# A change to a kernel

A Trainium2 kernel in raw Bass. Each change is traced through the code before it is run; then its result is given, and at the end why.

## The inputs

From the reference program:

~~~python
D_MODEL = 1024
BATCH = 1
SEQ = 512
DEPTH = 2
HEAD_DIM = 64
SWA_Q_HEADS = 8
SWA_KV_HEADS = 2
SWA_GROUP = SWA_Q_HEADS // SWA_KV_HEADS
SWA_WINDOW = 128
MOBA_HEADS = 8
MOBA_BLOCK = 256
MOBA_TOPK = 3
MOBA_Q_CHUNK = 128
HGRN_HEADS = 8
HGRN_DK = D_MODEL // HGRN_HEADS
HGRN_DV = D_MODEL // HGRN_HEADS
HGRN_WIDTH = HGRN_HEADS * HGRN_DK
HGRN_CHUNK = 64
D_FF = 2816
N_EVEN = (DEPTH + 1) // 2
N_ODD = DEPTH // 2
DEEPNORM_ALPHA = (2 * DEPTH) ** 0.25
DEEPNORM_BETA = (8 * DEPTH) ** -0.25
FFN_RES_WEIGHT = 0.5
LN_EPS = 1e-5
RMS_EPS = 1e-6
ATTN_SCALE = HEAD_DIM ** -0.5
SWA_Q_W = SWA_Q_HEADS * HEAD_DIM
SWA_KV_W = SWA_KV_HEADS * HEAD_DIM
MOBA_W = MOBA_HEADS * HEAD_DIM
EVEN_SPLITS = (SWA_Q_W, SWA_Q_W + SWA_KV_W, SWA_Q_W + 2 * SWA_KV_W,
               SWA_Q_W + 2 * SWA_KV_W + MOBA_W, SWA_Q_W + 2 * SWA_KV_W + 2 * MOBA_W)
EVEN_IN_WIDTH = SWA_Q_W + 2 * SWA_KV_W + 3 * MOBA_W
EVEN_OUT_WIDTH = SWA_Q_W + MOBA_W
_drawn_inputs = setup_inputs
def setup_inputs(seed: int = 0) -> dict:
    key = jax.random.key(seed)
    ks = jax.random.split(key, 13)
    f32 = jnp.float32
    def nrm(k, shape, scale):
        return jax.random.normal(k, shape, f32) * scale
    return {
        "x": nrm(ks[0], (BATCH, SEQ, D_MODEL), 1.0),
        "ffn_w1": nrm(ks[1], (DEPTH, 2, D_MODEL, D_FF), D_MODEL ** -0.5),
        "ffn_w3": nrm(ks[2], (DEPTH, 2, D_MODEL, D_FF), D_MODEL ** -0.5),
        "ffn_w2": nrm(ks[3], (DEPTH, 2, D_FF, D_MODEL), D_FF ** -0.5 * DEEPNORM_BETA),
        "ln_g": 1.0 + nrm(ks[4], (DEPTH, 3, D_MODEL), 0.02),
        "ln_b": nrm(ks[5], (DEPTH, 3, D_MODEL), 0.02),
        "attn_w_in": nrm(ks[6], (N_EVEN, D_MODEL, EVEN_IN_WIDTH), D_MODEL ** -0.5),
        "attn_sinks": nrm(ks[7], (N_EVEN, SWA_Q_HEADS), 1.0),
        "attn_w_out": nrm(ks[8], (N_EVEN, EVEN_OUT_WIDTH, D_MODEL), EVEN_OUT_WIDTH ** -0.5 * DEEPNORM_BETA),
        "hgrn_w_in": nrm(ks[9], (N_ODD, D_MODEL, 4 * HGRN_WIDTH), D_MODEL ** -0.5),
        "hgrn_norm_g": 1.0 + nrm(ks[10], (N_ODD, HGRN_DV), 0.02),
        "hgrn_w_out": nrm(ks[11], (N_ODD, HGRN_WIDTH, D_MODEL), HGRN_WIDTH ** -0.5 * DEEPNORM_BETA),
        "hgrn_lower_bounds": nrm(ks[12], (DEPTH, HGRN_WIDTH), 0.1),
    }
def setup_inputs(seed=0):
    import zlib
    import numpy as np
    out = dict(_drawn_inputs(seed))
    spreads = {}
    factors = {'attn_sinks': 8.0, 'hgrn_norm_g': 23.349, 'hgrn_lower_bounds': 8.0}
    for name, (base, spread) in spreads.items():
        noise = np.random.default_rng([zlib.crc32(name.encode()), seed]).standard_normal(out[name].shape)
        drawn = base * np.exp(spread * noise) if base else spread * noise
        out[name] = __import__('jax').numpy.asarray(drawn.astype(out[name].dtype))
    for name, factor in factors.items():
        out[name] = (out[name] * factor).astype(out[name].dtype)
    return out
~~~

## The kernel

This version passes the check below. Parts that the changes do not touch are left out, as marked.

~~~python
import numpy as np
import concourse.bass as bass
from concourse import mybir
from contextlib import ExitStack
F32 = mybir.dt.float32
F32R = mybir.dt.float32r
ALU = mybir.AluOpType
ACT = mybir.ActivationFunctionType
AX = mybir.AxisListType
P = 128
D = 1024
T = 512
DFF = 2816
NT = T // P
DC = D // P
GW = 256
NG = DFF // GW
SLAB = 2048
RING = 3
HALF = D // 2
# ... lines 21 to 27 left out
HALF_CHUNK = 64
FREE_AT_START = 4
HD = 64
# ... lines 31 to 34 left out
PHASES = [("ffn", (0, 0), (0, 0), 0.5), ("attn", 0, (0, 1), 1.0), ("ffn", (0, 1), (0, 2), 0.5),
          ("ffn", (1, 0), (1, 0), 0.5), ("hgrn", 0, (1, 1), 1.0), ("ffn", (1, 1), (1, 2), 0.5)]
# ... lines 37 to 39 left out
SIZES = {"ffn": (FFN_RING, 2, 3), "attn": (13, 4, 4), "hgrn": (20, 4, 4)}
PRODUCTS = ["P1", "P2", "P6", "P5", "P7", "P3", "P4"]
# ... lines 42 to 44 left out
RIGHT_USER = {RIGHT[name]: name for name in RIGHT}
RIGHT_HALF = {RIGHT[name]: i % 2 for i, name in enumerate(PRODUCTS)}
# ... lines 47 to 51 left out
ADDED = {"P1": 0, "P2": 2, "P6": 4, "P5": 6, "P7": 10, "P3": 14, "P4": 16}
N_ADDED = 18
def layout(phases):
    out, s, k, h = [], 0, 0, 0
    for ph in phases:
        out.append((s, k, h))
# ... lines 58 to 71 stand in the diff
def mixer_slabs(kind):
    first, between = MIXER_SLABS[kind]
    return first + [x for names in between for x in names] + [("down", 3)]
def mixer_blocks(kind):
    return 2 * sum(name != "down" for name, _ in mixer_slabs(kind))
def blocks_until(kind, name, group):
    slabs = mixer_slabs(kind)
    return 2 * sum(x[0] != "down" for x in slabs[:slabs.index((name, group)) + 1])
def held_quarter(kind, step):
    return step[0] == "quarter" and step[2] == 3 and step[1] == len(mixer_slabs(kind)) - 2
def mixer_schedule(kind):
    quarters = iter([("quarter", s, c) for s in range(2, len(mixer_slabs(kind)) - 1) for c in range(4)])
# ... lines 84 to 86 left out
    if kind == "attn":
        for u in range(3):
            steps += [("scores", u)] + ([("norm_probs", u - 1)] if u else []) + fill(1)
        for u in range(UNITS[4]):
            steps.append(("turn_probs", u))
            if u + 3 < UNITS[4]:
                steps.append(("scores", u + 3))
            if u + 2 < UNITS[4]:
                steps.append(("norm_probs", u + 2))
            steps += fill(FILLS[u][0])
            steps += [("values", u)] + fill(FILLS[u][1])
        return steps + fill(2)
    for g in range(4):
        own = [("level", g, a) for a in range(0 if g == 0 else 2, 8)] + [("turn_keys", g), ("updates", g)]
        n = 4 * len(MIXER_SLABS[kind][1][g]) - 4
        for at, step in enumerate(own):
            steps += [step] + fill(n * (at + 1) // len(own) - n * at // len(own))
        steps.append(("outputs", g))
        if g < 3:
            steps.append(("level", g + 1, 0))
        steps += fill(1) + [("norm", g)] + fill(1)
        if g < 3:
# ... lines 109 to 120 stand in the diff
def attention_unit(u):
    if u < UNITS[2]:
        return u // 2, SWA_UNITS[u % 2], u % 2, u % 2 == 1
    v = u - UNITS[2]
    return 4 + v // 3, MOBA_UNITS[v % 3], v % 3, v % 3 == 2
def unit_blocks(u):
# ... lines 127 to 129 left out
def build_trunk(nc, x_in, w1, w3, w2, ln_g, ln_b, aw_in, sinks, aw_out, hw_in, hnorm, hw_out, lbs_in, out,
                phases=None):
    phases = PHASES if phases is None else phases
# ... lines 133 to 135 left out
    slot_of, spare_slot, free = {}, {}, [0, 1, 2]
    for n, ph in enumerate(phases):
        s0 = bases[n][0]
        if ph[0] == "ffn":
            spare_slot[n] = free[2]
            for i in range(FFN_RING):
                slot_of[s0 + i] = free[i] if i < RING else free[1 - i % 2] if i < UPS else free[(i + 1 - UPS) % RING - 2]
# ... lines 143 to 147 left out
    before = [[p[0] for p in phases[:n] if p[0] != "ffn"] for n in range(len(phases))]
    block_base = [sum(mixer_blocks(kind) for kind in kinds) for kinds in before]
    out_base = [8 * kinds.count("hgrn") for kinds in before]
    with ExitStack() as ctx:
# ... lines 152 to 155 left out
        raw = sb("raw", [P, RING, SLAB])
        w_hi = sb("w_hi", [P, RING, SLAB], F32R)
        w_lo = sb("w_lo", [P, RING, SLAB], F32R)
        x = sb("x", [P, NT, D])
        xt_hi = sb("xt_hi", [P, DC, T], F32R)
        xt_lo = sb("xt_lo", [P, DC, T], F32R)
# ... lines 162 to 218 left out
        values = cut(2, NT, GW)
        out_gate = cut(2, NT, GW)
# ... lines 221 to 257 left out
        raw_landed = [sem(f"raw_landed{i}") for i in range(RING)]
        hi_ready = sem("hi_ready")
        lo_ready = sem("lo_ready")
# ... lines 261 to 296 left out
        proj_done = sem("proj_done")
        proj_kept = sem("proj_kept")
# ... lines 299 to 337 left out
        raw_free, w_free, raw_loads = {}, {}, {}
        last_raw, last_w, n_loads = {}, {}, [0] * RING
        for n, ph in enumerate(phases):
            s0, f = bases[n][0], ffn_index[n]
            names = mixer_slabs(ph[0]) if ph[0] != "ffn" else [None] * FFN_RING
            blocks, downs = block_base[n], bases[n][1]
            for i, name in enumerate(names):
                s, slot = s0 + i, slot_of[s0 + i]
                if name is None and i == UPS:
# ... lines 347 to 353 stand in the diff
                    g = min(i // 2, NG - 1)
                    last_w[slot] = (up3_done if i % 2 or i > UPS else up1_done, 2 * (NG * f + g) + 2)
                elif name is None and i == UPS + 2:
                    last_w[slot] = first_down_of_two, f + 1
                    downs += 1
                elif name is None or name[0] == "down":
                    last_w[slot] = y_done, 8 * (downs + 1) + 4 * (name == ("down", 2))
# ... lines 361 to 367 stand in the diff
                return [part[:].rearrange("p j t -> p (j t)")[:, k * T:(k + 1) * T].rearrange("p (j t) -> p j t", j=2)
                        for part in (h_hi, h_lo)]
            return a_hi[:, k - 2], a_lo[:, k - 2]
        def left_source(name):
            first, second = slice(0, T // 2), slice(T // 2, T)
            return {"A11": hid[:, :, first], "A21": hid[:, :, second], "A12": hid_odd[:, :, first],
                    "A22": hid_odd[:, :, second], "S1": left_sum1[:], "S2": hid[:, :, first],
                    "S3": hid[:, :, second], "S4": hid_odd[:, :, first]}[name]
        def right_parts(n, name):
            cols = slice(RIGHT_HALF[name] * SLAB // 2, (RIGHT_HALF[name] + 1) * SLAB // 2)
            return [part[:, spare_slot[n], cols].rearrange("p (c n) -> p c n", c=2) for part in (w_hi, w_lo)]
        def right_source(n, name):
# ... lines 380 to 382 left out
            slab = raw_odd[:] if slab else raw[:, spare_slot[n]]
            return slab.rearrange("p (c n) -> p c n", c=2)[:, :, half * HALF:(half + 1) * HALF]
        def right_free(f, p, name):
            at = PRODUCTS.index(RIGHT_USER[name])
            if at >= 2:
                return product_done, product_count(f, p, PRODUCTS[at - 2])
            if p:
                return product_done, product_count(f, p - 1, ("P4", "P3")[at])
# ... lines 391 to 393 left out
            return 2 * s + j if s < 2 else j
        block = ctx.enter_context(nc.Block())
        @block.sync
        def _(sp):
            def load_slab(s, src):
                if raw_free[s]:
# ... lines 400 to 405 stand in the diff
                else:
                    sp.wait_ge(lo_ready, bases[n][0] + 3)
                sp.dma_start(raw[:, spare_slot[n], :].rearrange("p (c n) -> p c n", n=D), src).then_inc(even_landed, 16)
            def load_odd(n, f, p, src):
                if p:
                    sp.wait_ge(right_lo_ready, right_count(f, p - 1, "T4"))
                elif n:
                    sp.wait_ge(ln_done, NT * n)
                sp.dma_start(raw_odd[:].rearrange("p (c n) -> p c n", n=D), src).then_inc(odd_landed, 16)
            def load_params(n):
                l, k = phases[n][2]
                if n:
                    sp.wait_ge(ln_done, NT * n)
                sp.dma_start(lng[:], ln_g[l, k:k + 1, :].broadcast_to([P, D])).then_inc(par_loaded[0], 16)
                sp.dma_start(lnb[:], ln_b[l, k:k + 1, :].broadcast_to([P, D])).then_inc(par_loaded[1], 16)
            def up_slab(w, g):
                return w[:, g * GW:(g + 1) * GW].rearrange("(c p) n -> p c n", p=P)
            def down_slab(w, g):
                return w[g * GW:(g + 1) * GW, :].rearrange("(c p) n -> p c n", p=P)
            def load_x(t):
                sp.dma_start(x[:, t, :], x_in[0, t * P:(t + 1) * P, :]).then_inc(x_loaded[t], 16)
            def load_x_half(t, half, landed):
                cols = slice(half * HALF, (half + 1) * HALF)
                sp.dma_start(x[:, t, cols], x_in[0, t * P:(t + 1) * P, cols]).then_inc(landed, 16)
            def load_first_half(half, src, landed):
                dst = raw[:, 0, half * SLAB // 2:(half + 1) * SLAB // 2]
                sp.dma_start(dst.rearrange("p (c n) -> p c n", n=GW),
                             src[:, half * DC // 2:(half + 1) * DC // 2, :]).then_inc(landed, 16)
            def load_small():
                sp.dma_start(sink_b[:], sinks[0:1, :].broadcast_to([P, 8])).then_inc(small_loaded, 16)
                sp.dma_start(norm_col[:], hnorm.rearrange("o p -> p o")).then_inc(small_loaded, 16)
                sp.dma_start(lb_rows[:], lbs_in.rearrange("l (h k) -> (l h) k", k=P)).then_inc(small_loaded, 16)
            for t in range(2):
                load_x_half(t, 0, x_half_loaded[t])
            for n, (kind, wi, _, _) in enumerate(phases):
# ... lines 441 to 471 left out
                            load_slab(s0 + 4 * p + 9, up_slab(b, 2 * p + 4))
                            load_odd(n, fi, p + 1, down_slab(c, 2 * p + 3))
                    for i, src in enumerate((down_slab(c, NG - 3), up_slab(b, NG - 1), down_slab(c, NG - 2),
                                             down_slab(c, NG - 1))):
                        load_slab(s0 + UPS + i, src)
                else:
# ... lines 478 to 483 stand in the diff
                                   "kb": moba + 512 + (g - 2) * GW, "vb": moba + 1024 + (g - 2) * GW}
                            src = down_slab(aw_out[0], g) if name == "down" else \
                                aw_in[0][:, col[name]:col[name] + GW].rearrange("(c p) n -> p c n", p=P)
                        else:
                            src = down_slab(hw_out[0], g) if name == "down" else \
                                hw_in[0][:, HGRN_PART[name] * D + g * GW:HGRN_PART[name] * D + (g + 1) * GW]\
                                .rearrange("(c p) n -> p c n", p=P)
                        load_slab(s0 + s, src)
            for t in range(NT - 1):
                sp.wait_ge(ln_done, NT * last_phase + t + 1)
                sp.dma_start(out[0, t * P:(t + 1) * P, :], x[:, t, :]).then_inc(out_stored, 16)
            for half in range(2):
                cols = slice(half * HALF, (half + 1) * HALF)
                sp.wait_ge(ln_done, NT * last_phase + NT + half)
                sp.dma_start(out[0, (NT - 1) * P:T, cols], x[:, NT - 1, cols]).then_inc(out_stored, 16)
            sp.wait_ge(out_stored, 16 * (NT + 1))
        @block.gpsimd
        def _(pool):
# ... lines 502 to 521 left out
            def attention_tables():
                for table, tiles in [(dist_swa, SWA_UNITS[0] + SWA_UNITS[1])] + list(zip(dist_moba, MOBA_UNITS)):
                    at = 0
# ... lines 525 to 534 left out
            def low(s):
                pool.wait_ge(hi_ready, s + 1)
                for part in range(4):
                    cols = slice(part * SLAB // 4, (part + 1) * SLAB // 4)
                    op = pool.tensor_tensor(w_lo[:, slot_of[s], cols], raw[:, slot_of[s], cols],
                                            w_hi[:, slot_of[s], cols].bitcast(F32), ALU.subtract)
                op.then_inc(lo_ready, 1)
# ... lines 542 to 551 left out
            pool.wait_ge(lo_ready, 2)
            low(2)
            for n, (kind, _, _, _) in enumerate(phases):
                s0 = bases[n][0]
                if kind == "ffn":
                    for j in range(RING, FFN_RING):
# ... lines 558 to 563 left out
                        norm_powers(n, tiles)
                        if n == last_phase and j == 0:
                            shift(n, tiles)
                else:
                    slabs, plan = mixer_slabs(kind), mixer_schedule(kind)
                    if kind == "attn":
# ... lines 570 to 576 stand in the diff
                            pool.tensor_tensor(rms[:], rms_in[:], neghalf[:], ALU.pow).then_inc(rms_ready, 1)
                        for s in split_at.get(at, ()):
                            if s <= len(slabs) and s0 + s < n_slabs:
                                low(s0 + s)
                    for j, tiles in ((0, (0, 1)), (1, (2, 3)), (2, ())):
                        if j and n < last_phase:
                            pool.wait_ge(ln_done, NT * n + 2 * j)
                            low(s0 + len(slabs) + j)
                        norm_powers(n, tiles)
        @block.scalar
        def _(act):
            def high(s):
                act.wait_ge(raw_landed[slot_of[s]], raw_loads[s])
                if w_free[s]:
                    act.wait_ge(*w_free[s])
                act.activation(w_hi[:, slot_of[s], :], raw[:, slot_of[s], :], ACT.Copy).then_inc(hi_ready, 1)
            def turn_high(turn, t):
                for b in range(2):
                    act.wait_ge(turn_done, 8 * turn + 2 * t + b + 1)
                    act.activation(xt_hi[:, 4 * b:4 * b + 4, t * P:(t + 1) * P],
                                   bank[4 + 2 * (t % 2) + b].rearrange("p (c n) -> p c n", n=P),
                                   ACT.Copy).then_inc(xt_hi_done, 1)
            def gates(G):
                for j in range(2):
# ... lines 601 to 603 left out
                    act.activation(gate[:, j, :], bank[j][:], ACT.Silu).then_inc(gate_done, 1)
            def left_high(f, p, name):
# ... lines 606 to 611 left out
                act.activation(left_parts(name)[0], left_source(name), ACT.Copy).then_inc(left_hi_ready, 1)
            def right_high(n, f, p, name):
# ... lines 614 to 618 left out
                act.activation(right_parts(n, name)[0], right_source(n, name), ACT.Copy).then_inc(right_hi_ready, 1)
            def hid_high(src, G, used, count):
                for j in range(2):
                    act.wait_ge(hid_done, 2 * G + j + 1)
                    act.wait_ge(used, count)
                    act.activation(h_hi[:, j, :], src[:, j, :], ACT.Copy).then_inc(h_hi_done, 1)
# ... lines 625 to 630 left out
            def first_turn_high(b):
                for t in range(2):
                    act.wait_ge(turn_done, 2 * b + t + 1)
                    act.activation(xt_hi[:, 4 * b:4 * b + 4, t * P:(t + 1) * P],
                                   bank[4 + 2 * t + b].rearrange("p (c n) -> p c n", n=P),
                                   ACT.Copy).then_inc(xt_hi_done, 1)
            first_turn_high(0)
            act.wait_ge(raw_half_landed, 16)
            act.activation(w_hi[:, 0, 0:SLAB // 2], raw[:, 0, 0:SLAB // 2], ACT.Copy).then_inc(hi_half_ready, 1)
            first_turn_high(1)
            act.wait_ge(raw_landed[0], 16)
            act.activation(w_hi[:, 0, SLAB // 2:SLAB], raw[:, 0, SLAB // 2:SLAB], ACT.Copy).then_inc(hi_ready, 1)
# ... lines 643 to 647 left out
            act.activation(lb_t[:].rearrange("p l h -> p (l h)"), bank[4][:, 0:16], ACT.Copy).then_inc(lb_exp, 1)
            act.wait_ge(set_up, 2)
            act.activation(lb_e[:], lb_t[:], ACT.Exp).then_inc(lb_exp, 1)
            def keep_block(kind, slabs, s, j, block):
                name, g = slabs[s]
                src = bank[proj_bank(s, j)]
                two_tiles = src.rearrange("p (t n) -> p t n", n=GW)
                act.wait_ge(proj_done, block + 1)
                if name == "q" and kind == "attn":
                    op = act.activation(q_t[:, g % 2, j, :], src, ACT.Copy, scale=SCALE)
                elif name == "kv" and j == 0:
                    act.activation(k_swa[0:HD, 0, :], src[0:HD, :], ACT.Copy).then_inc(kv_halves, 1)
                    op = act.activation(k_swa[HD:P, 1, :], src[HD:P, :], ACT.Copy)
                elif name == "kv":
                    op = act.activation(v_swa, src.rearrange("p (t n) -> p t n", n=P), ACT.Copy)
                elif name == "kb":
                    op = act.activation(k_moba[:, g % 2, j, :], src, ACT.Copy)
                elif name == "vb":
                    op = act.activation(v_moba[g % 2][:, 2 * j:2 * j + 2, :], two_tiles, ACT.Copy)
                elif name == "f":
                    if g:
                        act.wait_ge(keys_ready, 2 * (g - 1) + j + 1)
                    act.activation(sig_pos[:, j, :], src, ACT.Sigmoid)
# ... lines 671 to 680 stand in the diff
                    act.dma_start(k_swa[HD:P, 0, :], k_swa[0:HD, 0, :]).then_inc(kv_copied[0], 16)
                    act.wait_ge(proj_kept, block + 1)
                    act.dma_start(k_swa[0:HD, 1, :], k_swa[HD:P, 1, :]).then_inc(kv_copied[1], 16)
            def exponentials(u):
                pair, tiles, _, _ = attention_unit(u)
                act.wait_ge(neg_max_ready, u + 1)
                at = 0
                for i in range(2):
                    head = 2 * pair + i
                    for n_, (tile, keys) in enumerate(tiles):
                        part = probs[u % 3][:, at:at + len(keys) * P]
# ... lines 692 to 694 left out
                        at += len(keys) * P
# ... lines 696 to 699 left out
            def probs_first_bank(u):
                act.wait_ge(probs_turned, u + 1)
                act.activation(probs_t[:, u % 2, 0:4 * P], bank[4], ACT.Copy).then_inc(probs_t_act, 1)
            def pair_out_high(pair, K0):
                g, j = divmod(pair, 2)
                act.wait_ge(pair_done, pair + 1)
                src, dst = bank[6 + j], (odd_hi if g % 2 else h_hi)[:, j, :]
                if g == 3:
                    src, dst = src.rearrange("p (c n) -> p c n", c=2), last_h(xt_hi, j)
                elif g == 2:
                    act.wait_ge(y_done, 8 * (K0 + 1))
                act.activation(dst, src, ACT.Copy).then_inc(h_hi_done, 1)
            def turned_out_high(outs, K, last):
                if not outs:
                    act.wait_ge(small_loaded, 48)
                for j in range(2):
                    act.wait_ge(out_turned, outs + j + 1)
                    src, dst = bank[4 + j], h_hi[:, j, :]
                    if last:
                        src, dst = src.rearrange("p (c n) -> p c n", c=2), last_h(xt_hi, j)
                    elif K:
                        act.wait_ge(y_done, 8 * K)
                    act.activation(dst, src, ACT.Copy, scale=norm_col[:]).then_inc(h_hi_done, 1)
            for n, (kind, _, _, _) in enumerate(phases):
                s0, K0, H0 = bases[n]
                if kind == "ffn":
# ... lines 726 to 765 left out
                    for j in range(2):
                        act.wait_ge(hid_done, 2 * (G0 + NG))
                        act.activation(last_h(xt_hi, j), hid[:, j, :].rearrange("p (c n) -> p c n", c=2),
                                       ACT.Copy).then_inc(h_hi_done, 1)
                    if n < last_phase:
                        high(s0 + FFN_RING)
                        high(s0 + FFN_RING + 1)
                else:
                    slabs, plan = mixer_slabs(kind), mixer_schedule(kind)
                    block, outs = block_base[n], out_base[n]
                    for s in range(2):
                        for j in range(2):
# ... lines 778 to 784 stand in the diff
                            if name != "down" and step[2] % 2 == 1:
                                keep_block(kind, slabs, step[1], step[2] // 2, block)
                                block += 1
                        elif step[0] == "scores":
                            exponentials(step[1])
                        elif step[0] == "turn_probs":
                            probs_first_bank(step[1])
                        elif step[0] == "values" and attention_unit(step[1])[3]:
                            pair_out_high(attention_unit(step[1])[0], K0)
                        elif step[0] == "turn_keys":
                            for h in range(2):
                                act.wait_ge(keys_turned, 2 * step[1] + h + 1)
                                act.activation(keys_tok[:, h, :], bank[4 + h], ACT.Copy).then_inc(keys_tok_ready, 1)
                        elif step[0] == "outputs":
# ... lines 799 to 803 left out
                        elif step[0] == "turn_out":
# ... lines 805 to 810 left out
            for t in range(2):
                act.wait_ge(centred, NT * last_phase + t + 1)
                act.wait_ge(rstd_ready, NT * last_phase + t + 1)
                act.activation(x[:, t, :], x[:, t, :], ACT.Copy, scale=rstd[:, t:t + 1]).then_inc(scaled, 1)
        @block.vector
        def _(dve):
            def turn_low(turn, t):
                for b in range(2):
                    dve.wait_ge(xt_hi_done, 8 * turn + 2 * t + b + 1)
                    part = (slice(None), slice(4 * b, 4 * b + 4), slice(t * P, (t + 1) * P))
                    dve.tensor_tensor(xt_lo[part], bank[4 + 2 * (t % 2) + b].rearrange("p (c n) -> p c n", n=P),
                                      xt_hi[part].bitcast(F32), ALU.subtract).then_inc(xt_lo_done, 1)
            def hiddens(G):
                dst = (hid, hid_odd)[G % NG % 2]
                for j in range(2):
                    dve.wait_ge(gate_done, 2 * G + j + 1)
                    dve.wait_ge(up3_done, 2 * G + j + 1)
                    dve.tensor_tensor(dst[:, j, :], bank[2 + j][:], gate[:, j, :], ALU.mult).then_inc(hid_done, 1)
# ... lines 829 to 880 left out
            def combine_kept(f):
                def add(dst, src):
                    dve.tensor_tensor(dst, dst, src, ALU.add).then_inc(kept_combined, 1)
# ... lines 884 to 942 left out
            def norm_probs(u):
# ... lines 944 to 953 left out
                at = 0
# ... lines 955 to 967 left out
            def decays_and_keys(g, j, first_block):
                head = 2 * g + j
                dve.wait_ge(proj_kept, first_block + blocks_until("hgrn", "f", g) - 1 + j)
# ... lines 971 to 974 left out
            def level(g, a):
                q_, k_, par = qp[:, g % 2], ks[:, g % 2], g % 2
                dve.wait_ge(level_done, 8 * g + a + 1)
                if a == 0:
                    for i in range(2):
                        rows = slice(i * HALF_CHUNK, (i + 1) * HALF_CHUNK)
# ... lines 981 to 1004 left out
                else:
                    n_ = HALF_CHUNK // (2 * m)
                    for i in range(2):
                        rows = slice(i * HALF_CHUNK, (i + 1) * HALF_CHUNK)
                        dst = within_halves[rows, :, i, :].rearrange("p x (b two e) -> p x b two e", two=2, e=m)[:, :, :, 1, :]
                        own = pair_mask[rows, a - 1, i * HALF_CHUNK // 2:(i + 1) * HALF_CHUNK // 2]
                        op = dve.copy_predicated(dst, own.rearrange("p (b e) -> p b e", e=m)[:, None, :, :]
                                                 .broadcast_to([HALF_CHUNK, 8, n_, m]),
                                                 bank[2 + a % 2][rows, 0:8 * HALF_CHUNK // 2]
# ... lines 1014 to 1027 left out
                    if c < 2:
                        then(op)
                op.then_inc(states_ready, 1)
            def mean_squares(g):
                dve.wait_ge(squares_done, 2 * g + 2)
                then(dve.tensor_reduce(mean_sq[:], squares, AX.X, ALU.add))
# ... lines 1034 to 1040 stand in the diff
                        op = dve.scalar_tensor_tensor(
                            out=normed[:, t, h * P:(h + 1) * P],
                            in0=bank[4 + t // 2][:, (t % 2) * GW + h * P:(t % 2) * GW + (h + 1) * P],
                            scalar=rms[:, 2 * t + h:2 * t + h + 1], in1=out_gate[:, g % 2, t, h * P:(h + 1) * P],
                            op0=ALU.mult, op1=ALU.mult)
                op.then_inc(normed_ready, 1)
            def turned_out_low(g, H0):
                for j in range(2):
                    dve.wait_ge(h_hi_done, 2 * (H0 + g) + j + 1)
                    src, high_, low_ = bank[4 + j], h_hi[:, j, :], h_lo[:, j, :]
                    if g == 3:
                        src, high_, low_ = (src.rearrange("p (c n) -> p c n", c=2), last_h(xt_hi, j), last_h(xt_lo, j))
                    dve.scalar_tensor_tensor(out=low_, in0=src, scalar=norm_col[:], in1=high_.bitcast(F32),
                                             op0=ALU.mult, op1=ALU.subtract).then_inc(h_lo_done, 1)
            def last_down_and_norm(n, K, weight):
# ... lines 1056 to 1082 left out
                def normalise_halves(t):
                    dve.wait_ge(rstd_ready, NT * n + t + 1)
                    for half in range(2):
                        cols = slice(half * HALF, (half + 1) * HALF)
                        dve.scalar_tensor_tensor(out=x[:, t, cols], in0=x[:, t, cols], scalar=rstd[:, t:t + 1],
                                                 in1=lnb[:, cols], op0=ALU.mult, op1=ALU.add).then_inc(ln_done, 1)
# ... lines 1089 to 1121 left out
            def first_low(s):
                dve.wait_ge(hi_ready, s + 1)
                dve.tensor_tensor(w_lo[:, s, :], raw[:, s, :], w_hi[:, s, :].bitcast(F32),
                                  ALU.subtract).then_inc(lo_ready, 1)
            def first_turn_low(b):
                for t in range(2):
                    dve.wait_ge(xt_hi_done, 2 * b + t + 1)
                    part = (slice(None), slice(4 * b, 4 * b + 4), slice(t * P, (t + 1) * P))
                    dve.tensor_tensor(xt_lo[part], bank[4 + 2 * t + b].rearrange("p (c n) -> p c n", n=P),
                                      xt_hi[part].bitcast(F32), ALU.subtract).then_inc(xt_lo_done, 1)
            def first_low_half(half, ready, done):
                dve.wait_ge(ready, 1)
                cols = slice(half * SLAB // 2, (half + 1) * SLAB // 2)
# ... lines 1135 to 1161 left out
            for n, (kind, _, _, weight) in enumerate(phases):
                s0, K0, H0 = bases[n]
                if kind == "ffn":
# ... lines 1165 to 1210 left out
                    for j in range(2):
                        dve.wait_ge(h_hi_done, 2 * (H0 + 2) + j + 1)
                        dve.tensor_tensor(last_h(xt_lo, j), hid[:, j, :].rearrange("p (c n) -> p c n", c=2),
                                          last_h(xt_hi, j).bitcast(F32), ALU.subtract).then_inc(h_lo_done, 1)
                    last_down_and_norm(n, K0 + 1, weight)
                else:
                    slabs, plan = mixer_slabs(kind), mixer_schedule(kind)
# ... lines 1218 to 1255 left out
        def _(pe):
            def three(out_, w, xs, first, last):
                pe.matmul(out_, w[0], xs[0], start=first, stop=False)
                pe.matmul(out_, w[0], xs[1], start=False, stop=False)
                return pe.matmul(out_, w[1], xs[0], start=False, stop=last)
            def features(out_, slot, j, tok, first_slab=False):
                for c in range(DC):
                    if first_slab and c == DC // 2:
                        pe.wait_ge(lo_ready, 1)
                        pe.wait_ge(xt_lo_done, 4)
                    cols = slice(c * GW + j * P, c * GW + (j + 1) * P)
# ... lines 1267 to 1281 left out
            def up(s, G, done, freed, b0):
                pe.wait_ge(lo_ready, s + 1)
                for j in range(2):
                    pe.wait_ge(freed, 2 * G - 1 + j)
                    features(bank[b0 + j], slot_of[s], j, slice(0, T)).then_inc(done, 1)
            def product(n, f, p, name, b0):
# ... lines 1288 to 1291 left out
                at = PRODUCTS.index(name)
                q, last_user = (p, PRODUCTS[at - 2]) if at >= 2 else (p - 1, ("P4", "P3")[at])
                for t in range(2):
                    tok = slice(t * P, (t + 1) * P)
# ... lines 1296 to 1305 left out
            def begin(n, first_two):
                K = bases[n][1]
# ... lines 1308 to 1318 left out
                else:
# ... lines 1320 to 1322 left out
                    pe.wait_ge(lo_ready, bases[n][0] + 1)
# ... lines 1324 to 1328 left out
                pe.wait_ge(lo_ready, bases[n][0] + 2)
# ... lines 1330 to 1341 left out
            def down(s, K, H):
# ... lines 1343 to 1351 left out
            def down_quarter(s, K, H, t, banks, last=False, odd=False):
                slot = slot_of[s]
                if t == 0:
                    pe.wait_ge(lo_ready, s + 1)
                    pe.wait_ge(h_lo_done, 2 * H + 2)
                for k in (2 * t, 2 * t + 1):
# ... lines 1358 to 1360 left out
                    for c in range(2):
                        cols = slice(c * D + half * HALF, c * D + (half + 1) * HALF)
# ... lines 1363 to 1365 left out
            def end_mixer(s, K, H):
                def quarter(t, which, first, last):
                    slot = slot_of[s + which]
                    for half in range(2):
                        if which and t < 2:
                            pe.wait_ge(y_added, FREE_AT_START + 8 * (K - 1) + min(5 + 2 * t + half, 6))
                        for c in range(2):
                            cols = slice(c * D + half * HALF, c * D + (half + 1) * HALF)
# ... lines 1374 to 1376 left out
                pe.wait_ge(lo_ready, s + 2)
# ... lines 1378 to 1383 left out
            def last_downs(n, s, K, H):
                def part(which, tiles):
                    slot = slot_of[s + which]
                    for t in tiles:
                        for half in range(2):
                            for c in range(2):
                                cols = slice(c * D + half * HALF, c * D + (half + 1) * HALF)
# ... lines 1391 to 1396 left out
                pe.wait_ge(lo_ready, s + 1)
# ... lines 1398 to 1400 left out
                pe.wait_ge(lo_ready, s + 2)
# ... lines 1402 to 1410 left out
            def token_tiles(out_, slot, tiles, n_, first_col):
                for t in tiles:
                    at = t * n_ % T
                    tok = slice(t * P, (t + 1) * P)
                    for c in range(DC):
                        cols = slice(c * GW + first_col, c * GW + first_col + n_)
                        mm = three(out_[:, at:at + n_], (xt_hi[:, c, tok], xt_lo[:, c, tok]),
                                   (w_hi[:, slot, cols], w_lo[:, slot, cols]), c == 0, c == DC - 1)
                return mm
            def mixer_first_two(s0, slabs):
                def first_two(s, half, tiles):
                    for j in tiles:
                        out_ = bank[proj_bank(s, j)]
                        if slabs[s][0] == "kv" and j == 1:
                            mm = token_tiles(out_, slot_of[s0 + s], [2 * half, 2 * half + 1], P, P)
                        else:
                            tok = slice(half * T // 2, (half + 1) * T // 2)
                            mm = features(out_[:, tok], slot_of[s0 + s], j, tok)
                        if half:
                            mm.then_inc(proj_done, 1)
                return first_two
            def ffn_first_two(s0):
                def first_two(s, half, tiles):
                    tok = slice(half * T // 2, (half + 1) * T // 2)
                    for j in tiles:
                        mm = features(bank[2 * s + j][:, tok], slot_of[s0 + s], j, tok,
                                      s0 + s + half + j == 0)
                        if half:
# ... lines 1439 to 1453 stand in the diff
                                   (xt_hi[:, c, :], xt_lo[:, c, :]), c == 0, c == DC - 1)
                else:
                    mm = token_tiles(out_, slot, [2 * j + half], GW, 0)
                if half == 1:
                    mm.then_inc(proj_done, 1)
            def scores(u, blocks_needed):
# ... lines 1460 to 1463 left out
                pe.wait_ge(proj_kept, blocks_needed)
# ... lines 1465 to 1467 left out
                at = 0
                for tile, keys in tiles:
                    for i in range(2):
                        rows = slice(i * HD, (i + 1) * HD)
                        kt = k_swa[rows, g, :] if pair < 4 else k_moba[rows, g % 2, pair % 2, :]
                        mm = pe.matmul(psum[:, (2 + i) * T + at:(2 + i) * T + at + len(keys) * P],
                                       q_t[rows, g % 2, pair % 2, tile * P:(tile + 1) * P],
# ... lines 1475 to 1477 left out
            def turn_probs(u):
                blocks = 2 * unit_blocks(u)
# ... lines 1480 to 1487 left out
            def weigh_values(u, blocks_needed, H0):
                pair, tiles, _, ends = attention_unit(u)
                pe.wait_ge(proj_kept, blocks_needed)
# ... lines 1491 to 1495 left out
                for tile, keys in tiles:
                    for key in keys:
                        for i in range(2):
# ... lines 1499 to 1501 left out
                            at = (i * unit_blocks(u) + b) * P
# ... lines 1503 to 1507 left out
            def level_products(g, a, blocks_needed):
                if a == 0:
                    pe.wait_ge(proj_kept, blocks_needed)
# ... lines 1511 to 1516 left out
                for x_ in range(8):
                    h, c = divmod(x_, 4)
                    for i in range(1 if m == HALF_CHUNK else 2):
# ... lines 1520 to 1527 left out
                        out_ = bank[2 + a % 2][i * HALF_CHUNK:(i + 1) * HALF_CHUNK, x_ * n_:(x_ + 1) * n_]
                        mm = pe.matmul(out_, ks[:, g % 2, h, keys], rhs, start=True, stop=True)
# ... lines 1530 to 1537 left out
                    mm.then_inc(keys_turned, 1)
            def updates(g, blocks_needed):
                pe.wait_ge(level_merged, 7 * g + 7)
                pe.wait_ge(keys_tok_ready, 2 * g + 2)
                pe.wait_ge(proj_kept, blocks_needed)
                for h in range(2):
                    for c in range(3):
# ... lines 1545 to 1551 stand in the diff
                        out_ = bank[4 + c // 2][:, (c % 2) * GW + h * P:(c % 2) * GW + (h + 1) * P]
                        chunk = slice(c * P, (c + 1) * P)
                        mm = pe.matmul(out_, within[:, h, chunk], values[:, g % 2, c, h * P:(h + 1) * P],
                                       start=True, stop=c == 0)
                        if c:
                            mm = pe.matmul(out_, qp[:, g % 2, h, chunk], state[:, h, c - 1, :], start=False, stop=True)
                    if c % 2:
                        mm.then_inc(outputs_done, 1)
            def turn_out(src):
# ... lines 1561 to 1565 left out
            for n, (kind, _, _, _) in enumerate(phases):
                s0, K0, H0 = bases[n]
                if kind == "ffn":
# ... lines 1569 to 1573 left out
                    for p in range(NP):
                        G = G0 + 2 * p + 2
# ... lines 1576 to 1586 left out
                    G = G0 + NG - 1
# ... lines 1588 to 1592 left out
                else:
                    slabs, plan = mixer_slabs(kind), mixer_schedule(kind)
                    banks = bank[0:2] if kind == "attn" else bank[6:8]
                    first = block_base[n]
                    block = first + 4
                    begin(n, mixer_first_two(s0, slabs))
                    for step in plan:
                        what, g = step[0], step[1]
                        if what == "quarter":
# ... lines 1602 to 1604 left out
                            elif name == "down":
                                if step[2] == 0 and kind == "attn":
                                    pe.wait_ge(proj_kept, block)
                                down_quarter(s0 + step[1], K0 + group, H0 + group, step[2], banks,
                                             odd=kind == "attn" and group == 1)
                            else:
                                if kind == "attn" and step[2] == 0:
                                    downs = sum(x[0] == "down" for x in slabs[:step[1]])
# ... lines 1613 to 1615 left out
                        elif what == "norm_probs":
                            pass
                        elif what == "scores":
                            group = attention_unit(step[1])[0] // 2
                            scores(step[1], first + blocks_until(kind, "q", group))
                        elif what == "turn_probs":
                            turn_probs(step[1])
                        elif what == "values":
                            group = attention_unit(step[1])[0] // 2
                            weigh_values(step[1], first + (blocks_until(kind, "vb", group) if group > 1 else 2), H0)
                        elif what == "level":
                            level_products(g, step[2], first + blocks_until(kind, "q", g))
# ... lines 1628 to 1636 stand in the diff
                            pe.wait_ge(normed_ready, g + 1)
                            turn_out(normed)
                    end_mixer(s0 + len(slabs) - 2, K0 + 3, H0 + 3)
_INS = ["x", "ffn_w1", "ffn_w3", "ffn_w2", "ln_g", "ln_b", "attn_w_in", "attn_sinks", "attn_w_out",
        "hgrn_w_in", "hgrn_norm_g", "hgrn_w_out", "hgrn_lower_bounds"]
def kernel(**inputs):
# ... lines 1643 to 1646 left out
    for name in _INS:
        a = np.ascontiguousarray(inputs[name])
        arrays[f"in_{name}"] = a
        args.append(nc.dram_tensor(f"in_{name}", a.shape, mybir.dt.from_np(a.dtype), kind="ExternalInput").ap())
    args.append(nc.dram_tensor("out_x", (1, T, D), F32, kind="ExternalOutput").ap())
    build_trunk(nc, *args)
    return run_bass_kernel_spmd(nc, [arrays], core_ids=[0]).results[0]["out_x"]
~~~

## The check

Each version is built for the chip and then run in the instruction-level simulator with its race detector on. The run must end, and the outputs must be finite and agree with the reference within bounds. A version can fail by a data race, a semaphore race, a deadlock, NaN or inf, wrong values, a read of memory that it has not written, or a refusal by the build. The simulator fills memory that was never written with NaN and refuses most reads of bytes that still belong to an earlier tile. The race detector takes semaphore waits and drains, with what follows from them, as order. Queue order serves between TensorE's matmuls and transposes, except in the row-tile case below; on another engine it does not order a compute instruction's write after an earlier compute instruction's read, whatever the distance. It also counts as data races, when nothing orders them, two engines on one PSUM bank and 32-partition quadrant, reads included; two matmuls from different row tiles of one tiling mode into one bank and quadrant; and two Pool instructions in which different Q7 cores both read or both write the same 16 partitions, the cores being counted from each operand's start partition. A wait on an engine's compute instruction covers its earlier compute instructions. Most reads of SBUF or PSUM bytes last written under another tensor's name are refused, padding included.

## Change 1, to the kernel above

~~~diff
--- before.py
+++ after.py
@@ -58,14 +58,16 @@
         sizes = SIZES[ph[0]]
         s, k, h = s + sizes[0], k + sizes[1], h + sizes[2]
     return out, s
-HGRN_PART = {"q": 0, "f": 1, "v": 2, "g": 3}
+HGRN_PART = {"q": 0, "f": 1}
+VG_HALF = {"vg0": 0, "vg1": 1}
 MIXER_SLABS = {
     "attn": ([("kv", 0), ("q", 0)],
              [[("q", 1), ("kb", 2), ("q", 2), ("vb", 2), ("down", 0), ("kb", 3), ("q", 3), ("vb", 3), ("down", 1),
                ("down", 2)]]),
     "hgrn": ([("f", 0), ("q", 0)],
-             [[("v", 0), ("g", 0), ("f", 1), ("q", 1), ("g", 1)], [("v", 1), ("down", 0), ("f", 2), ("q", 2), ("g", 2)],
-              [("v", 2), ("f", 3), ("q", 3), ("down", 1)], [("v", 3), ("g", 3), ("down", 2)]]),
+             [[("vg0", 0), ("vg1", 0), ("f", 1), ("q", 1), ("vg0", 1)],
+              [("vg1", 1), ("down", 0), ("f", 2), ("q", 2), ("vg0", 2)],
+              [("vg1", 2), ("f", 3), ("q", 3), ("down", 1)], [("vg0", 3), ("vg1", 3), ("down", 2)]]),
 }
 UNITS = [0, 4, 8, 14, 20]
 FILLS = {u: (1, (0, 1, 1, 1, 2, 1, 2, 1, 2, 1, 2)[u] if u < 11 else int(u == 12)) for u in range(UNITS[4])}
@@ -109,12 +111,13 @@
             steps.append(("level", g + 1, 1))
         steps += fill(2) + [("turn_out", g)] if g < 3 else [("turn_out", g)] + fill(2)
     return steps
-def splits(plan, urgent, reach):
+def splits(plan, slabs, urgent, reach):
     out = {}
     for at, step in enumerate(plan):
-        if step[0] == "quarter" and step[2] == 3:
+        if step[0] == "quarter" and step[2] == 3 and slabs[step[1]][0] != "vg0":
             near = [i for i in range(at + 1, min(at + 1 + reach, len(plan))) if plan[i][0] in urgent]
-            out.setdefault(near[0] if near else at, []).append(step[1] + RING)
+            freed = [step[1] - 1, step[1]] if slabs[step[1]][0] == "vg1" else [step[1]]
+            out.setdefault(near[0] if near else at, []).extend(s + RING for s in freed)
     return out
 SWA_UNITS = [[(0, [0]), (1, [0, 1])], [(2, [1, 2]), (3, [2, 3])]]
 MOBA_UNITS = [[(0, [0]), (1, [0, 1])], [(2, [0, 1, 2])], [(3, [0, 1, 2, 3])]]
@@ -347,7 +350,7 @@
                     last_raw[slot] = right_lo_ready, right_count(f, NP - 1, "T2")
                     last_w[slot] = product_done, product_count(f, NP - 1, "P4")
                 raw_free[s], w_free[s] = last_raw.get(slot), last_w.get(slot)
-                n_loads[slot] += 1
+                n_loads[slot] += 2 if name is not None and name[0] in VG_HALF else 1
                 raw_loads[s] = 16 * n_loads[slot]
                 last_raw[slot] = lo_ready, s + 1
                 if name is None and (i < UPS or i == UPS + 1):
@@ -361,7 +364,7 @@
                     downs += name is not None
                 else:
                     blocks += 2
-                    last_w[slot] = proj_done, blocks
+                    last_w[slot] = proj_done, blocks + 2 * (name[0] == "vg0")
         def left_parts(name):
             k = LEFT_SLOT[name]
             if k < 2:
@@ -400,6 +403,14 @@
                     sp.wait_ge(*raw_free[s])
                 dst = raw[:, slot_of[s], :]
                 sp.dma_start(dst.rearrange("p (c n) -> p c n", n=src.shape[-1]), src).then_inc(raw_landed[slot_of[s]], 16)
+            def load_vg(s, half, g):
+                sp.wait_ge(*raw_free[s])
+                dst = raw[:, slot_of[s], :].rearrange("p (c n) -> p c n", n=2 * GW)
+                rows = hw_in[0].rearrange("(c p) n -> p c n", p=P)[:, 4 * half:4 * half + 4, :]
+                for k in range(2):
+                    first = (2 + k) * D + g * GW
+                    sp.dma_start(dst[:, :, k * GW:(k + 1) * GW],
+                                 rows[:, :, first:first + GW]).then_inc(raw_landed[slot_of[s]], 16)
             def load_even(n, f, p, src):
                 if p:
                     sp.wait_ge(right_lo_ready, right_count(f, p - 1, "T2"))
@@ -478,6 +489,9 @@
                     for s, (name, g) in enumerate(mixer_slabs(kind)):
                         if s == RING:
                             load_params(n)
+                        if name in VG_HALF:
+                            load_vg(s0 + s, VG_HALF[name], g)
+                            continue
                         if kind == "attn":
                             swa, moba = 8 * HD, 8 * HD + 4 * HD
                             col = {"q": g * GW if g < 2 else moba + (g - 2) * GW, "kv": swa,
@@ -570,7 +584,7 @@
                         attention_tables()
                     low(s0 + RING)
                     low(s0 + RING + 1)
-                    split_at = splits(plan, ("outputs",), 2)
+                    split_at = splits(plan, slabs, ("outputs",), 2)
                     for at, step in enumerate(plan):
                         if step[0] == "outputs":
                             pool.wait_ge(rms_asked, step[1] + 1)
@@ -671,10 +685,10 @@
                     op = act.activation(sig_neg[:, j, :], src, ACT.Sigmoid, scale=-1.0)
                 elif name == "q":
                     op = act.activation(qp[:, g % 2, j, :], src, ACT.Silu)
-                elif name == "g":
-                    op = act.activation(out_gate[:, g % 2, 2 * j:2 * j + 2, :], two_tiles, ACT.Silu)
                 else:
-                    op = act.activation(values[:, g % 2, 2 * j:2 * j + 2, :], two_tiles, ACT.Copy)
+                    t = 2 * VG_HALF[name] + j
+                    act.activation(values[:, g % 2, t, :], src[:, 0:GW], ACT.Copy)
+                    op = act.activation(out_gate[:, g % 2, t, :], src[:, GW:2 * GW], ACT.Silu)
                 op.then_inc(proj_kept, 1)
                 if name == "kv" and j == 0:
                     act.wait_ge(kv_halves, 1)
@@ -778,7 +792,7 @@
                             keep_block(kind, slabs, s, j, block)
                             block += 1
                         high(s0 + s + RING)
-                    split_at = splits(plan, ("turn_out", "outputs"), 1)
+                    split_at = splits(plan, slabs, ("turn_out", "outputs"), 1)
                     for at, step in enumerate(plan):
                         if step[0] == "quarter":
                             name = slabs[step[1]][0]
@@ -1034,7 +1048,7 @@
                 dve.tensor_scalar(rms_in[:], mean_sq[:], 1.0 / P, RMS_EPS, ALU.mult, ALU.add).then_inc(rms_asked, 1)
             def norm_outputs(g, first_block):
                 dve.wait_ge(rms_ready, g + 1)
-                dve.wait_ge(proj_kept, first_block + blocks_until("hgrn", "g", g))
+                dve.wait_ge(proj_kept, first_block + blocks_until("hgrn", "vg1", g))
                 dve.wait_ge(keys_tok_ready, 2 * g + 2)
                 for t in range(NT):
                     for h in range(2):
@@ -1439,15 +1453,25 @@
                             mm.then_inc((up1_done, up3_done)[s], 1)
                 return first_two
             def projected(s, name, quarter, block):
-                slot = slot_of[s]
                 j, half = divmod(quarter, 2)
+                first = s - VG_HALF.get(name, 0)
+                slot = slot_of[first + half] if name in VG_HALF else slot_of[s]
                 if quarter == 0:
                     pe.wait_ge(lo_ready, s + 1)
+                if name == "vg0" and quarter == 1:
+                    pe.wait_ge(lo_ready, s + 2)
                 if half == 0:
                     pe.wait_ge(proj_kept, block - 1)
                 out_ = bank[j]
-                token_major = name in ("v", "g", "vb")
-                if not token_major:
+                if name in VG_HALF:
+                    t = 2 * VG_HALF[name] + j
+                    tok = slice(t * P, (t + 1) * P)
+                    for c in range(DC // 2):
+                        cols = slice(c * 2 * GW, (c + 1) * 2 * GW)
+                        c_ = half * DC // 2 + c
+                        mm = three(out_, (xt_hi[:, c_, tok], xt_lo[:, c_, tok]), (w_hi[:, slot, cols], w_lo[:, slot, cols]),
+                                   c_ == 0, c_ == DC - 1)
+                elif name != "vb":
                     for c in range(4 * half, 4 * half + 4):
                         cols = slice(c * GW + j * P, c * GW + (j + 1) * P)
                         mm = three(out_, (w_hi[:, slot, cols], w_lo[:, slot, cols]),
@@ -1545,7 +1569,8 @@
                         mm = pe.matmul(bank[2 + h][:, c * P:(c + 1) * P], keys_tok[:, h, c * P:(c + 1) * P],
                                        values[:, g % 2, c, h * P:(h + 1) * P], start=True, stop=True)
                 mm.then_inc(updates_done, 1)
-            def outputs(g):
+            def outputs(g, blocks_needed):
+                pe.wait_ge(proj_kept, blocks_needed)
                 pe.wait_ge(states_ready, g + 1)
                 for c in range(4):
                     for h in range(2):
@@ -1628,9 +1653,9 @@
                         elif what == "turn_keys":
                             turn_keys(g, H0 + g)
                         elif what == "updates":
-                            updates(g, first + blocks_until(kind, "v", g))
+                            updates(g, first + blocks_until(kind, "vg1", g) - 1)
                         elif what == "outputs":
-                            outputs(g)
+                            outputs(g, first + blocks_until(kind, "vg1", g))
                         elif what == "norm":
                             pass
                         else:
~~~

### Trace

1. The hunks in order.
- Slab tables: slabs `v`, `g` become `vg0`, `vg1` (`VG_HALF`).
- `splits` takes `slabs`, skips `vg0` and triggers two slabs after `vg1`.
- `n_loads` grows by 2 for such a slab; `last_w` gets two extra blocks for `vg0`.
- `load_vg`: two DMAs into `raw`, both on `raw_landed[slot]`; the load loop calls it.
- Pool and ACT pass `slabs` to `splits`.
- `keep_block` writes `values` and `out_gate` for one token tile out of one bank.
- `norm_outputs` waits on `vg1` blocks.
- `projected` accumulates a 512-column bank from two slabs.
- `outputs` gains a `proj_kept` wait; `updates` waits for one block fewer than `vg1`'s end.

2. Slab positions. Index 0 f0, 1 q0, 2 vg0_0, 3 vg1_0, 4 f1, 5 q1, 6 vg0_1, 7 vg1_1, 8 down0, 9 f2, 10 q2, 11 vg0_2, 12 vg1_2, 13 f3, 14 q3, 15 down1, 16 vg0_3, 17 vg1_3, 18 down2, 19 down3. That is 20, as `"hgrn": (20, 4, 4)` says. Each vg1 directly follows its vg0, so `first = s - VG_HALF.get(name, 0)` names the right pair. The f, q and down slabs keep their indices, and two blocks per non-down slab keep every other `blocks_until` value.

3. Layout of a slab. `dst` is `raw` viewed as `[128, 4, 512]`, 4*512 = 2048 = `SLAB`. `rows` is `[128, 4, 4096]`, chunks `4*half` to `4*half+3`. `first = (2 + k) * D + g * GW` takes the old v part (2) at k=0 and the g part (3) at k=1, 256 columns each. The columns 0:256 are v, 256:512 are gate. Both sides agree in shape, and the last dim is contiguous.

4. Do two DMAs on one semaphore confuse a wait? `n_loads[slot] += 2` makes `raw_loads` the total of every load so far, and `high` waits for that total. The Trainium skill's DMA page warns that a partial value from two DMAs in flight proves nothing; here only the full sum is waited for. The next load into the slot waits `lo_ready` of this slab, which follows `hi_ready`, which follows the full wait. No wait is met by a mixture. `load_vg` unpacks `raw_free[s]` without a None test; index 2 of phase 4 has had earlier users of every slot, so it is set.

5. Matmuls. For vg0, quarter 0: j=0, half=0, slot of vg0, c_ 0..3, tile 0, `start` only at c_=0. Quarter 1: half=1, `slot_of[first + 1]`, c_ 4..7, `stop` at 7, then `proj_done`. Quarters 2, 3 do tile 1 in bank 1. For vg1, t=2 and 3, and half 0 reads vg0's slot again. `cols` is 512 wide at `c*512`, matching step 3; lhsT is `[128,128]`, output 512 fp32 columns, one bank. All four tiles get contraction over 1024 rows in chunk order. Between the two halves of a group, do other matmuls touch banks 0 and 1? Levels use banks 2 and 3, updates 2 and 3, outputs 4 and 5, downs `bank[6:8]`. The f and q slabs already stay open across two quarters in banks 0 and 1. The group is undisturbed.

6. Bank reuse: half 0 waits `proj_kept >= block - 1`, so block-2, the last in the same j, has been read by ACT before `start`. In half 1 the bank is not yet announced, so ACT is not in it. No PE/ACT overlap on one bank.

7. Is vg0's weight overwritten before vg1 uses it? `last_w[slot] = proj_done, blocks + 2` for vg0 counts vg1's two blocks. For index 2: blocks (relative) become 6, plus 2 gives 8, which is after t=3. `high(5)` therefore waits for it. Pool's `low` follows `hi_ready`, so `w_lo` is covered too.

8. Is the order of `high` and `low` still ascending? Triggers: q3 of slab 3 gives 5, 6; of 4 gives 7; 5 gives 8; 7 gives 9, 10; 8 gives 11; 9 gives 12; 10 gives 13; 12 gives 14, 15; 13 gives 16; 14 gives 17; 15 gives 18; 17 gives 19, 20; 18 gives 21, dropped on Pool by `s <= len(slabs)`. Slabs 3 and 4 come from the start lines. Ascending, none missed or repeated. ACT's and Pool's postponements reach at most 1 and 2 steps, shorter than a slab's quarters, so they keep the order.

9. Deadlock question: `vg0` quarter 1 needs `lo_ready` of vg1. Slab 3 is split by the start lines `high(s0 + s + RING)` and `low(s0 + RING)`. Slab 7 is triggered at 4's q3, a full slab before 6. Slab 12 comes from 9's q3. Slab 17 comes from 14's q3; group 2 has 12 quarters (12, 13, 14) before `outputs(2)`, so it lands at `outputs(2)`; four down1 quarters lie between that and slab 16. PE issues `outputs(2)` without needing 17, so no cycle.

10. Group 3: n = 8, own has 8 steps, hence 7 quarters precede `updates(3)`: all of 16, and q0..q2 of 17. `updates` reads c in 0..2; tile 2 completes at q1 of 17. The wait `blocks_until(vg1) - 1` asks exactly through tile 2. Had it asked for tile 3, PE would have blocked on its own later quarter; the minus one avoids that. Then q3 of 17, then `outputs(3)` waits for tile 3, already issued. Slabs 19 and 20 are split at `outputs(3)`; down2 (18) was triggered at 15's q3, and `end_mixer` needs 19 only after. Group 0 has 14 of 16 quarters before `updates(0)`, covering slabs 2 and 3. Groups 1 and 2 begin with vg1. No cycle.

11. Reads by other engines. `outputs(g)` now reads tile 3 of `values` under its own new wait. `norm_outputs` waits for `blocks_until("hgrn", "vg1", g)`, so all four gate tiles are written. ACT's two ops per block, with the increment on the second, are covered by "a wait on an engine's compute instruction covers its earlier compute instructions".

12. Is the write of g over g-2 ordered? `values[:, 0]` for g=2 is now first written at slab 11, earlier than the v slab's old place at 12. Slab 11's quarters follow `outputs(1)`, and `outputs(0)` is far earlier on PE; the block's `proj_done` comes after those matmuls, which the PSUM page says start and complete in program order. `out_gate[:, 0]` was read by DVE's `norm_outputs(0)`; PE waits `normed_ready` in its `turn_out` step of group 0, before slab 11, so the same `proj_done` covers that read. For g=3, slab 16 follows `turn_out(1)`, likewise. For g=1 the parity-1 halves are first written at slab 6, with no earlier reader in this phase.

13. Early write of `out_gate[:, 0]` at slab 2 instead of 3: the arena lines behind `cut` are left out. `values` and `out_gate` are separate cuts, and `values[:, 0]` was already written at slab 2. An overlay with something live only there is not shown.

14. Operands: `src[:, 0:GW]` and `values[:, g % 2, t, :]` are both `[128, 256]`. ACT may read PSUM and write SBUF. `name != "vb"` leaves q, kb, f in the feature branch. The attn callers of `splits` get no vg names, so `freed` is the old value.

15. Weighing: no fault found. The riskiest new access is vg1's half 0 reading vg0's slot; `last_w[slot] = proj_done, blocks + 2 * (name[0] == "vg0")` closes it. The left-out arena and DVE lines are the remaining doubt. The forecast is that the version will pass.

Verdict before the run: it passes the check (chance of passing: 90 in 100).

### Result

The version passed the check. It also gave the right result on a Trainium2 chip.

## Why change 1 passed

A near version deadlocked:

~~~text
DeadlockException: Deadlock detected!
simulate(): machine quiescent with 65 timeline(s) still parked — deadlock:
  core 0 I-1096: parked on SemWait { wait: SyncWait { sync_type: semaphore, id: 180, ant_name: Some("rms_asked"), wait_mode: sem_ge_imm, wait_value: Some(4), wait_reg: None }, receive_overhead_ns: 35 }
  core 0 I-15296: parked on SemWait { wait: SyncWait { sync_type: semaphore, id: 154, ant_name: Some("proj_kept"), wait_mode: sem_ge_imm, wait_value: Some(50), wait_reg: None }, receive_overhead_ns: 29 }
[cut]
~~~

From that version to this one:

~~~diff
--- before.py
+++ after.py
@@ -1570,5 +1570,6 @@
                                        values[:, g % 2, c, h * P:(h + 1) * P], start=True, stop=True)
                 mm.then_inc(updates_done, 1)
-            def outputs(g):
+            def outputs(g, blocks_needed):
+                pe.wait_ge(proj_kept, blocks_needed)
                 pe.wait_ge(states_ready, g + 1)
                 for c in range(4):
@@ -1653,7 +1654,7 @@
                             turn_keys(g, H0 + g)
                         elif what == "updates":
-                            updates(g, first + blocks_until(kind, "vg1", g))
+                            updates(g, first + blocks_until(kind, "vg1", g) - 1)
                         elif what == "outputs":
-                            outputs(g)
+                            outputs(g, first + blocks_until(kind, "vg1", g))
                         elif what == "norm":
                             pass
~~~

The place most easily broken is the wait inside `updates` for group 3. That group's `own` has 8 steps and n is 8, so one quarter follows each step. Seven quarters precede `updates(3)`: all of slab 16 and q0 to q2 of slab 17. Tile 3 of `values` is finished only by q3 of slab 17, which PE issues after `updates(3)`.

`updates` reads only `for c in range(3)`, and tile 2 is complete after q1. `blocks_until(kind, "vg1", g) - 1` therefore asks for just what is already issued. The new wait in `outputs(g, blocks_needed)` covers tile 3, after q3.

The near version lacked the `- 1`. The attention phase has 9 non-down slabs, or 18 blocks; the hgrn phase has 16, or 32; so `updates(3)` waited for `proj_kept` 18 + 32 = 50. The message shows an instruction parked on exactly `proj_kept` 50. That this is PE's `updates(3)` is likely, since the message names no engine. The other printed wait, `rms_asked` 4, is Pool's `step[1] + 1` at `outputs(3)`, downstream of the stall.

The rule comes from the code: PE cannot wait for a block whose last quarter stands later in its own stream. The message confirms that the near version stalls.

The trace in hindsight. The forecast was right. Step 10 decided it: it counted 7 quarters before `updates(3)`, and named the fault that the near version had, PE blocked "on its own later quarter". Recounted, n = 4*3 - 4 = 8, six levels plus two steps make 8, and the seventh quarter is q2 of slab 17. Step 11 named the matching wait in `outputs`. 

Step 13 rested on the left-out `cut` lines. Step 5's list of banks in use rested partly on left-out lines. The pass shows no conflict at either place, and the correct result on the chip agrees.

To carry over. When a change merges or reorders projection slabs, recount which quarters PE has issued before each of its own `proj_kept` waits, and ask only for the tiles that step reads, moving the wait for the rest to the later reader.
